# A change to a kernel

A Trainium2 kernel in raw Bass. Each change is traced through the code before it is run; then its result is given, and at the end why.

## The inputs

From the reference program:

~~~python
D_MODEL = 1024
BATCH = 1
SEQ = 256
DEPTH = 4
N_MIXERS = 3
EPS = 1e-6
SB_HEAD_DIM = 64
SB_HEADS = D_MODEL // SB_HEAD_DIM
Q_BLOCK = 128
CHUNK = 128
SG_WIDTH = D_MODEL
SG_GROUPS = 8
SG_HEAD_DIM = SG_WIDTH // SG_GROUPS
SSM_GROUP = 16
SSM_GROUPS = D_MODEL // SSM_GROUP
SSM_STATE = 64
DT_MIN = 1e-3
DT_MAX = 1e-1
D_FF = 2816
CONV_K = 3
N_A = (DEPTH + 2) // 3
N_B = (DEPTH + 1) // 3
N_C = DEPTH // 3
DEPTH_2 = 1
GRID_W = 64
CTX_LEN = 256
ROPE_THETA = 10000.0
V_HEAD_DIM = 128
QK_NOPE_DIM = 128
QK_ROPE_DIM = 64
Q_LORA_RANK = 256
KV_LORA_RANK = 256
MLA_HEADS = D_MODEL // (2 * V_HEAD_DIM)
MLA_WIDTH = MLA_HEADS * V_HEAD_DIM
QK_HEAD_DIM = QK_NOPE_DIM + QK_ROPE_DIM
HGRN_KEY_DIM = 128
HGRN_VAL_DIM = 128
HGRN_HEADS = D_MODEL // (2 * HGRN_VAL_DIM)
HGRN_WIDTH = HGRN_HEADS * HGRN_KEY_DIM
CHUNK_2 = 64
MIX_WIDTH = MLA_WIDTH + HGRN_HEADS * HGRN_VAL_DIM
IN_COLS = sum(IN_SIZES)
D_FF_2 = -(-8 * D_MODEL // (3 * 256)) * 256
_drawn_inputs = setup_inputs
def setup_inputs(seed=0):
    out = dict(first_inputs(seed))
    for name, value in second_inputs(seed + 1).items():
        if name != "x":
            out[name + "_2"] = value
    return out
def setup_inputs(seed=0):
    import zlib
    import numpy as np
    out = dict(_drawn_inputs(seed))
    spreads = {}
    factors = {'sg_norm_g': 2.915,
     'ssm_lam_re': 8.0,
     'ssm_log_dt': 2.725,
     'ssm_b_re': 3.581,
     'ssm_b_im': 3.573,
     'ssm_c_re': 3.613,
     'ssm_c_im': 3.474,
     'ffn_conv_b': 4.426,
     'ctx_2': 4.007,
     'g_norm_mix_2': 3.686,
     'g_norm_ffn_2': 3.736,
     'g_q_norm_2': 8.0,
     'w_uq_2': 2.977,
     'g_kv_norm_2': 8.0,
     'lb_fwd_2': 7.446,
     'lb_bwd_2': 8.0,
     'g_hgrn_norm_2': 8.0}
    for name, (base, spread) in spreads.items():
        noise = np.random.default_rng([zlib.crc32(name.encode()), seed]).standard_normal(out[name].shape)
        drawn = base * np.exp(spread * noise) if base else spread * noise
        out[name] = __import__('jax').numpy.asarray(drawn.astype(out[name].dtype))
    for name, factor in factors.items():
        out[name] = (out[name] * factor).astype(out[name].dtype)
    return out
~~~

## The kernel

This version passes the check below. Parts that the changes do not touch are left out, as marked.

~~~python
from contextlib import ExitStack
import numpy as np
import concourse.bass as bass
from concourse import mybir
F32 = mybir.dt.float32
R32 = mybir.dt.float32r
BF16 = mybir.dt.bfloat16
ALU = mybir.AluOpType
ACT = mybir.ActivationFunctionType
AX = mybir.AxisListType
P = 128
T = 256
D = 1024
KT = D // P
EPS = 1e-6
UNIT = 2048
RING = 3
# ... lines 18 to 23 left out
STARTS = [sum(n for _, n in PLAN[:i]) for i in range(len(PLAN) + 1)]
UNITS = STARTS[-1]
MODS = (STARTS[7], 8), (STARTS[14], 16)
def split_index(u):
    return u - sum(min(max(u - m, 0), n) for m, n in MODS)
def unit_of(s):
    for m, n in MODS:
# ... lines 31 to 33 left out
def is_mod(u):
    return any(m <= u < m + n for m, n in MODS)
# ... lines 36 to 38 left out
def vector_columns():
    at, n = {}, 0
    for name, k in (("norm_g", 4 * 2 * KT), ("final_norm_g", KT), ("sg_norm_g", KT), ("ssm_d", KT),
                    ("conv", 4 * 2 * FT * 4), ("b_mod", 6 * KT), ("g_mix", KT), ("g_ffn", KT),
# ... lines 43 to 48 left out
VC, NVEC = vector_columns()
CI, CNU, CNO, CON, CMK, CTR, CRT, CTB, CRO = 0, 128, 256, 384, 512, 640, 768, 832, 896
# ... lines 51 to 71 left out
def program(nc, wst, vec, cst, xin, sgw, sgb, sbc, ctxin, ropes, out):
    with ExitStack() as ctx:
        def sb(name, shape, dt=F32):
            return ctx.enter_context(nc.sbuf_tensor(name, shape, dt))
        def sem(name):
            return ctx.enter_context(nc.semaphore(name))
        raw = sb("raw", [P, RING, UNIT])
        whi = sb("whi", [P, RING, UNIT], R32)
        wlo = sb("wlo", [P, RING, UNIT], R32)
        XH = sb("XH", [P, KT, 2 * T], R32)
        XL = sb("XL", [P, KT, 2 * T], R32)
        HH = sb("HH", [P, 2, T], R32)
        HL = sb("HL", [P, 2, T], R32)
        XT = sb("XT", [P, KT, T])
        AR = sb("AR", [P, 20480])
        VEC = sb("VEC", [P, NVEC])
        CST = sb("CST", [P, NCST])
# ... lines 89 to 95 stand in the diff
        PS = ctx.enter_context(nc.psum_tensor("PS", [P, 8, 512], F32))
        def ar(off, *shape):
            n = int(np.prod(shape))
            v = AR[:, off:off + n]
            if len(shape) == 2:
                return v.rearrange("p (a b) -> p a b", b=shape[1])
            if len(shape) == 3:
                return v.rearrange("p (a b c) -> p a b c", b=shape[1], c=shape[2])
            return v
        ident, negU, negones, ones = (CST[:, o:o + P] for o in (CI, CNU, CNO, CON))
        tril = CST[:, CTR:CTR + P]
# ... lines 107 to 112 stand in the diff
        SG = ar(5120, 2, T)
        HID = ar(5632, 2, T)
        RMS = SM[:, 0:T]
        RSTD = SM[:, T:2 * T]
        B0 = 6144
        QK = ar(B0, 2 * KT, T)
        V = ar(B0 + 4096, 2, D)
        ZC = ar(B0 + 6144, 2, 768)
        EX = ar(B0 + 7680, 2, 768)
# ... lines 122 to 143 left out
        W5 = [[AR[:, 2048 * a + 512 * i:2048 * a + 512 * i + 512] for i in range(4)] for a in range(3)]
        def s5(i):
            return AR[:, B0 + 6144 + 32 * i:B0 + 6176 + 32 * i]
        Z5, E5, MAG, PH, NN, ARE, AIM, CFR, CFI, T0, T1, AER, AEI = (s5(i) for i in range(13))
        DEN, DENI = (MODV[:, 16 * i:16 * i + 16, :].rearrange("p a b -> p (a b)") for i in range(2))
        LR = VEC[:, VC["lam_re"]:VC["lam_re"] + 32]
        LI = VEC[:, VC["lam_im"]:VC["lam_im"] + 32]
        DT = VEC[:, VC["log_dt"]:VC["log_dt"] + 32]
        AR64, AI64, JRE, JIM, JA, JB, JC, JD = (SM[:, 32 * i:32 * i + 32] for i in range(8))
# ... lines 153 to 172 left out
        RT = [AR[0:64, MW + 2560:MW + 3584], AR[0:64, 4096:5120]]
        EQ = [ar(1024 * d, 4, T) for d in range(2)]
        W1, W2, W3 = (AR[:, 2048 + 1024 * i:3072 + 1024 * i] for i in range(3))
# ... lines 176 to 180 left out
        KA = [GL[d][:, 0] for d in range(2)]
        MX, NMX, PSM, PRS = (SM[:, 8 * i:8 * i + 8] for i in range(4))
        LBD = SM[:, 32:48].rearrange("p (d h r) -> p d h r", d=2, h=4)
        LBM, LBS, LBV, OML = (SM[:, 48 + 8 * i:56 + 8 * i].rearrange("p (d h) -> p d h", d=2) for i in range(4))
        EL = [SM[:, 80 + 16 * d:96 + 16 * d].rearrange("p (h c) -> p h c", c=4) for d in range(2)]
        names = ["const_in", "x_in", "sg_in", "s5_in", "w_hi", "w_lo", "w_used", "pp_taken", "sq_ready",
                 "norm_sum", "rms_ready", "rstd_ready", "xn_ready", "op_hi", "op_lo", "conv0", "conv1",
                 "silu_ready", "hid_ready", "hh_ready", "hl_ready", "acc_taken", "setup", "zc_ready",
                 "ex_ready", "ln_ready", "sp_ready", "wb_ready", "sc_ready", "c_ready", "o_ready",
# ... lines 190 to 196 stand in the diff
                 "scan_r", "exp_r", "kw_ready", "d1_ready", "e1_ready", "e2_ready", "qk_ready", "kwt", "kwt_out",
                 "s0_sum", "s_ready", "at_sum", "kd_sum", "at_out", "kd_out", "su_sum", "h_out", "h_sq", "h_sum",
                 "h_rms", "h_y"]
        S = {n: sem(n) for n in names}
        w_loaded = [sem(f"w_loaded{i}") for i in range(RING)]
        block = ctx.enter_context(nc.Block())
        @block.sync
        def _(sp):
            sp.dma_start(VEC[:, :], vec).then_inc(S["const_in"], 16)
            sp.dma_start(CST[:, :], cst).then_inc(S["const_in"], 16)
            sp.dma_start(XT[:, :, :], xin).then_inc(S["x_in"], 16)
            for u in range(RING):
                sp.dma_start(raw[:, u, :], wst[u]).then_inc(w_loaded[u], 16)
            def load(u0, j, it=None):
                u = u0 + j
                before = u - RING
                step = 0 if it is None else it * RING
                if is_mod(before):
                    sp.wait_ge(S["w_used"], before + 1 + step)
                else:
                    sp.wait_ge(S["w_lo"], split_index(before) + 1 + step)
                    if before in RAW_USED:
                        sp.wait_ge(S["w_used"], before + 1)
                src = wst[u] if it is None else wst[bass.ds(u + step, 1)].squeeze(0)
                sp.dma_start(raw[:, u % RING, :], src).then_inc(w_loaded[u % RING], 16)
            def loads(u0, u1):
                n = (u1 - u0) // RING if not any(u0 <= u + RING < u1 for u in RAW_USED) else 0
                if n > 1:
                    with sp.Fori(0, n) as it:
                        for j in range(RING):
                            load(u0, j, it)
                    u0 += n * RING
                for u in range(u0, u1):
                    load(u, 0)
            cuts = [RING] + sorted([m + RING for m, _ in MODS] + [m + n + RING for m, n in MODS] + [IN0 + RING])\
# ... lines 232 to 237 left out
        def limit(u):
            return next((split_index(m) for m, _ in MODS if u < m), split_index(UNITS))
        @block.scalar
        def _(act):
            t = Tally()
            def split_hi(s, it=None):
                u, r = unit_of(s), s % RING
                step = 0 if it is None else it
                act.wait_ge(w_loaded[u % RING], 16 * (u // RING + 1) + 16 * step)
                if s >= RING:
                    act.wait_ge(S["w_used"], unit_of(s - RING) + 1 + RING * step)
                act.activation(whi[:, r, :], raw[:, u % RING, :], ACT.Copy).then_inc(S["w_hi"], 1)
# ... lines 250 to 253 left out
            def used(u, step=0):
                act.wait_ge(S["w_used"], u + 1 + step)
# ... lines 256 to 265 left out
            def norm(shift=None, at=0):
                rms()
                for k in range(KT):
# ... lines 269 to 272 left out
                    else:
                        sh = MODV[:, shift[0] + k, shift[1]:shift[1] + 1]
# ... lines 275 to 290 left out
            def ffn(layer, conv=True, aside=None, tail=None):
                u0, q0, up0, hid0 = t.u, t.pp, t.up, t.hid
                def up(j, it=None):
                    k = 0 if it is None else it
                    u = u0 + 2 + 3 * (j // 2 - 1) + j % 2 if j >= 2 else u0 + j
                    act.wait_ge(S["w_used"], u + 1 + 3 * k)
                    if conv:
                        for i in range(2):
                            c = VC["conv"] + (layer * FT + j) * 8 + 4 * i
                            w2 = VEC[:, c + 2:c + 3] if it is None else VEC[:, bass.ds(it * 16 + c + 2, 1)]
                            cb = VEC[:, c + 3:c + 4] if it is None else VEC[:, bass.ds(it * 16 + c + 3, 1)]
# ... lines 302 to 305 left out
                        act.activation(SG[:, j % 2, :], CA[:, j % 2, 1, :], ACT.Silu).then_inc(S["silu_ready"], 1)
                    else:
                        act.activation(SG[:, j % 2, :], PS[:, 4 + (q0 + j) % 2, T:2 * T], ACT.Silu)\
                            .then_inc(S["silu_ready"], 1)
                def hidden(h, it=None):
                    k = 0 if it is None else it
                    act.wait_ge(S["hid_ready"] if conv else S["pp_taken"], (up0 if conv else q0) + 2 * h + 2 + 2 * k)
                    if h > 0:
                        act.wait_ge(S["w_used"], u0 + 2 + 3 * h + 3 * k)
                    act.activation(HH[:, :, :], HID, ACT.Copy).then_inc(S["hh_ready"], 1)
                if not conv:
                    act.preload_act_table(ACT.Silu)
# ... lines 318 to 382 left out
            def gating():
# ... lines 384 to 392 left out
                act.activation(SM[:, 2:4], SM[:, 0:2], ACT.Sqrt, bias=vcol("eps", 0), scale=1.0 / D)\
# ... lines 394 to 396 left out
                    used(t.u)
                    act.activation(GU[:, 2 * n:2 * n + 2, :],
                                   PS[:, 4 + t.pp % 2, :].rearrange("p (a b) -> p a b", a=2),
                                   ACT.Gelu_apprx_tanh).then_inc(S["pp_taken"], 1)
                    t.u += 1
                    t.pp += 1
                for n in range(4):
                    act.wait_ge(S["gy_ready"], n + 1)
                    act.activation(XH[:, 2 * n:2 * n + 2, 0:T], GU[:, 2 * n:2 * n + 2, :], ACT.Copy)\
# ... lines 406 to 411 stand in the diff
                    act.activation(tab, tab, ACT.Sin, scale=6.283185).then_inc(S["s5_table"], 1)
            def state_space():
                for n in range(4):
                    ahead(t.u)
                    used(t.u)
                    if n == 0:
                        act.wait_ge(S["s5_moved"], 1)
                    act.activation(U5[:, 2 * n:2 * n + 2, :],
                                   PS[:, 4 + t.pp % 2, :].rearrange("p (a b) -> p a b", a=2), ACT.Copy)\
# ... lines 421 to 426 stand in the diff
                    y = U5[:, :, 64 * c:64 * c + 64]
                    act.activation(y, y, ACT.Gelu_apprx_tanh).then_inc(S["gelu5"], 1)
                    act.wait_ge(S["gelu5"], c + 1)
                    act.activation(XH[:, :, 64 * c:64 * c + 64], y, ACT.Copy).then_inc(S["op_hi"], 1)
                t.op += 4
                def ready(mp):
                    for j in (2 * mp, 2 * mp + 1):
                        ahead(t.u)
                        used(t.u)
# ... lines 436 to 442 left out
            def last_mixer():
# ... lines 444 to 499 left out
                for i in range(6):
# ... lines 501 to 511 left out
                    for _ in range(2 if i < 4 else 0):
                        item(n)
                        n += 1
                act.wait_ge(S["mla_om"], 8)
                for i in range(2):
                    step()
                    b = wide(t.wide)
                    for s in range(2):
                        a = act.activation(GK[1][:, s, 2 * i:2 * i + 2, :], PS[:, b:b + 2, s * T:(s + 1) * T], ACT.Copy)
# ... lines 521 to 526 stand in the diff
                act.wait_ge(S["wide_taken"], t.wide)
                for d in range(2):
                    act.activation(GK[d], GK[d], ACT.Sigmoid).then_inc(S["sig_ready"], 1)
                act.preload_act_table_set("natural_log_exp_and_others")
                for d in range(2):
                    act.wait_ge(S["f_ready"], d + 1)
                    act.activation(GL[d], GK[d], ACT.Ln).then_inc(S["lf_ready"], 1)
                for d in range(2):
                    act.wait_ge(S["scan_r"], d + 1)
# ... lines 536 to 545 left out
                t.u = sum(MODS[1])
                ahead(t.u)
                act.wait_ge(S["h_out"], 1)
                act.activation(W2, PS[:, 0:2, :].rearrange("p a b -> p (a b)"), ACT.Square).then_inc(S["h_sq"], 1)
                act.wait_ge(S["h_sum"], 1)
                act.activation(W3, PS[:, 2:4, :].rearrange("p a b -> p (a b)"), ACT.Sqrt, bias=vcol("eps", 0),
                               scale=1.0 / P).then_inc(S["h_rms"], 1)
                act.wait_ge(S["h_y"], 3)
                act.activation(XH[:, 4:8, 0:T], W1.rearrange("p (h t) -> p h t", h=4), ACT.Copy)\
                    .then_inc(S["op_hi"], 1)
# ... lines 556 to 562 stand in the diff
            squares(lambda mp: None)
            norm()
            attention()
            norm()
            ffn(0)
            norm()
            act.dma_start(GW, sgw).then_inc(S["sg_in"], 16)
            act.dma_start(GB, sgb).then_inc(S["sg_in"], 16)
            gating()
# ... lines 572 to 595 left out
        def _(dve):
            t = Tally()
            def split_lo(s, it=None):
                u, r = unit_of(s), s % RING
                step = 0 if it is None else it
                dve.wait_ge(S["w_hi"], s + 1 + RING * step)
                dve.tensor_tensor(wlo[:, r, :], raw[:, u % RING, :], whi[:, r, :].bitcast(F32), ALU.subtract)\
# ... lines 603 to 607 left out
            def used(u):
                dve.wait_ge(S["w_used"], u + 1)
# ... lines 610 to 617 left out
            def norm(g, src=XT, shift=None, at=0):
                rstd()
                for k in range(KT + 1):
# ... lines 621 to 623 left out
                    if k >= 1:
# ... lines 625 to 627 left out
                        else:
                            dve.wait_ge(S["op_hi"], t.op + k)
                            sh = MODV[:, shift[0] + m, shift[1]:shift[1] + 1]
                            dve.scalar_tensor_tensor(XL[:, m, at:at + T], XN[:, m, :], sh,
                                                     XH[:, m, at:at + T].bitcast(F32), ALU.add, ALU.subtract)\
                                .then_inc(S["op_lo"], 1)
                t.op += KT
            def norm_stream(name):
                rstd()
                for k in range(KT):
# ... lines 638 to 648 stand in the diff
                dve.scalar_tensor_tensor(MODG[:, i], sc, 1.0, g, ALU.add, ALU.mult).then_inc(S["mod_gain"], 1)
            def gain(i):
                return lambda k: vcol("norm_g", i * KT + k)
            def mod_gain(i, s):
                return lambda k: MODG[:, i, k, s:s + 1]
            def residual():
                for mp in range(4):
                    ahead(t.u)
                    used(t.u)
# ... lines 658 to 662 left out
            def ffn(layer, conv=True, aside=None):
                u0, q0, up0, hid0 = t.u, t.pp, t.up, t.hid
                def up(j, it=None):
                    k = 0 if it is None else it
                    bank = PS[:, 4 + (q0 + j) % 2, :].rearrange("p (a b) -> p a b", a=2)
                    if conv:
                        dve.wait_ge(S["conv0"], up0 + j + 1 + 2 * k)
                        for back in (1, 2):
                            for i in range(2):
                                c = VC["conv"] + (layer * FT + j) * 8 + 4 * i + 2 - back
                                w = VEC[:, c:c + 1] if it is None else VEC[:, bass.ds(it * 16 + c, 1)]
                                y = CA[:, j % 2, i, back:T]
                                ins = dve.scalar_tensor_tensor(y, bank[:, i, 0:T - back], w, y, ALU.mult, ALU.add)
# ... lines 676 to 683 left out
                    else:
# ... lines 685 to 687 left out
                        dve.tensor_tensor(HID[:, j % 2, :], bank[:, 0, :], SG[:, j % 2, :], ALU.mult)\
# ... lines 689 to 712 left out
                for mp in range(4):
# ... lines 714 to 716 left out
                    else:
                        for m in (2 * mp, 2 * mp + 1):
                            ins = dve.scalar_tensor_tensor(XT[:, m, :], PS[:, mp, (m % 2) * T:(m % 2 + 1) * T],
                                                           MODV[:, 5 * KT + m, 0:1], XT[:, m, :],
# ... lines 721 to 749 left out
            def gating():
# ... lines 751 to 758 left out
                for c in range(2):
                    dve.tensor_tensor_reduce(GJ[:, c, :], GV[:, c, :], GV[:, c, :], 1.0, 0.0, ALU.mult, ALU.add,
                                             SM[:, c:c + 1]).then_inc(S["gss_ready"], 1)
                dve.wait_ge(S["grms_ready"], 1)
                dve.reciprocal(SM[:, 4:6], SM[:, 2:4]).then_inc(S["grstd_ready"], 1)
                dve.wait_ge(S["grstd_ready"], 1)
                for c in range(2):
                    dve.tensor_scalar(GV[:, c, :], GV[:, c, :], SM[:, 4 + c:5 + c], None, ALU.mult)\
# ... lines 767 to 769 left out
                for g in range(8):
                    if g % 2 == 0:
                        dve.wait_ge(S["mix_ready"], g // 2 + 1)
                    dve.scalar_tensor_tensor(
                        GS[:, g, :].rearrange("p (c t) -> p c t", c=2),
                        PS[:, g // 2, (g % 2) * T:(g % 2 + 1) * T].rearrange("p (c t) -> p c t", c=2),
                        vcol("sg_norm_g", g), GB[:, g, :].unsqueeze(1).broadcast_to([P, 2, P]),
# ... lines 777 to 798 left out
                dve.wait_ge(S["s5_turned"], 1)
                dve.wait_ge(S["s5_clear"], 1)
                for i, b in enumerate((BRE, BIM)):
                    for q in range(4):
                        r = slice(32 * q, 32 * q + 32)
                        dve.tensor_copy(b[r, :, q % 2, :],
                                        PS[r, 2 * i:2 * i + 2, :].rearrange("p a (k n) -> p (a k) n", n=P))\
                            .then_inc(S["s5_b"], 1)
            def state_space():
# ... lines 808 to 813 stand in the diff
                        link(dve.memset(SM[:, 64:128], 0.0))
                    if n == 1:
                        turned()
                    t.u += 1
                    t.pp += 1
                dve.wait_ge(S["s5_moved"], 1)
                t.u += MODS[0][1]
                def tables(s):
                    return (AR[:, B0 + 2048 * i + 512 * (s % 4):B0 + 2048 * i + 512 * (s % 4) + 512] for i in range(3))
                def halves(v):
                    return v.rearrange("p (a b) -> p a b", a=2)
                def products(s):
                    wk, b = W5[s % 3], 2 * (s % 2)
                    tc, ts, _ = tables(s)
                    dve.wait_ge(S["bu_ready"], s + 1)
                    if s >= 3:
                        dve.wait_ge(S["y5_ready"], s - 2)
# ... lines 831 to 835 left out
                def scans(s):
# ... lines 837 to 840 left out
                    if s >= 4:
                        dve.wait_ge(S["jump"], 2 * (s - 3))
# ... lines 843 to 851 left out
                    dve.scalar_tensor_tensor(wk[2], wk[3], -1.0, ts, ALU.mult, ALU.mult)\
                        .then_inc(S["rot_ready"], 1)
                    if s < 12:
# ... lines 855 to 857 left out
                        ins.then_inc(S["jump_parts"], 1)
                        dve.wait_ge(S["jump_parts"], s + 1)
                        dve.tensor_tensor(JRE[:, c8], JA[:, c8], JB[:, c8], ALU.subtract).then_inc(S["jump"], 1)
                        dve.tensor_tensor(JIM[:, c8], JC[:, c8], JD[:, c8], ALU.add).then_inc(S["jump"], 1)
                def outputs(c):
                    tok = slice(64 * c, 64 * c + 64)
                    dve.wait_ge(S["y5_ready"], 4 * c + 4)
# ... lines 865 to 867 left out
                    ins.then_inc(S["y5_sum"], 1)
# ... lines 869 to 871 left out
                for st in range(17):
                    if st < 16:
                        products(st)
                    if st >= 1:
                        scans(st - 1)
                    if st >= 6 and st % 4 == 2:
                        outputs(st // 4 - 1)
                    if st >= 7 and st % 4 == 3:
                        lows(st // 4 - 1)
                outputs(3)
# ... lines 882 to 888 stand in the diff
                    dve.wait_ge(S["glu_sig"], j + 1)
                    dve.tensor_tensor(CA[:, j % 2, 0, :], PS[:, 4 + t.pp % 2, 0:T], SG[:, j % 2, :], ALU.mult)\
                        .then_inc(S["pp_taken"], 1)
                    dve.wait_ge(S["pp_taken"], t.pp + 1)
                    dve.tensor_tensor(XT[:, j, :], XT[:, j, :], CA[:, j % 2, 0, :], ALU.add)\
                        .then_inc(S["glu_mul"], 1)
                    t.u += 1
                    t.pp += 1
            def last_mixer():
                raw_lb = VEC[:, VC["lb_fwd"]:VC["lb_fwd"] + 16].rearrange("p (d h r) -> p d h r", d=2, h=4)
                link(dve.tensor_tensor(LBM, raw_lb[:, :, :, 0], raw_lb[:, :, :, 1], ALU.max))
                link(dve.tensor_tensor(LBD[:, :, :, 0], raw_lb[:, :, :, 0], LBM, ALU.subtract))
                dve.tensor_tensor(LBD[:, :, :, 1], raw_lb[:, :, :, 1], LBM, ALU.subtract).then_inc(S["lb_d"], 1)
                dve.wait_ge(S["lb_e"], 1)
                link(dve.tensor_tensor(LBS, LBD[:, :, :, 0], LBD[:, :, :, 1], ALU.add))
                link(dve.reciprocal(LBS, LBS))
                link(dve.tensor_tensor(LBV, LBD[:, :, :, 0], LBS, ALU.mult))
                link(dve.tensor_scalar(OML, LBV, -1.0, 1.0, ALU.mult, ALU.add))
                for _ in range(2):
                    ahead(t.u)
                    t.u += 1
# ... lines 910 to 923 left out
                def b4(v):
                    return v.unsqueeze(1).broadcast_to([64, 4, T])
# ... lines 926 to 954 left out
                for i in range(6):
                    ahead(t.u)
                    t.u += 1
                    for _ in range(2 if i < 4 else 1):
                        item(n)
                        n += 1
                for i in range(2):
                    ahead(t.u)
                    t.u += 1
                dve.wait_ge(S["op_hi"], t.op + 1)
                dve.wait_ge(S["mla_om"], 8)
# ... lines 966 to 971 stand in the diff
                    dve.wait_ge(S["sig_ready"], d + 1)
                    for h in range(4):
                        g = GK[d][:, :, h, :]
                        ins = dve.tensor_scalar(g, g, OML[:, d, h:h + 1], LBV[:, d, h:h + 1], ALU.mult, ALU.add)
                    ins.then_inc(S["f_ready"], 1)
                for d in range(2):
                    dve.wait_ge(S["lf_ready"], d + 1)
                    link(dve.tensor_scalar(GK[d], GK[d], -1.0, 1.0, ALU.mult, ALU.add))
                    t1 = W1.rearrange("p (h t) -> p h t", h=4)
# ... lines 981 to 1001 left out
                    for tt, at in ((W2, mid), (W3, end)):
                        ins = dve.tensor_tensor(tt.rearrange("p (c t) -> p c t", t=CH), b,
                                                b[:, :, at:at + 1].broadcast_to([P, 16, CH]), ALU.subtract)
# ... lines 1005 to 1012 left out
                    dve.tensor_tensor(GK[d][:, 0], W3.rearrange("p (h t) -> p h t", h=4), GK[d][:, 0], ALU.mult)\
                        .then_inc(S["qk_ready"], 1)
                    dve.wait_ge(S["qk_ready"], d + 1)
                kwt = W1, W2
                for d in range(2):
                    dve.wait_ge(S["kwt"], d + 1)
                    dve.tensor_copy(kwt[d], PS[:, 4 + 2 * d:6 + 2 * d, :].rearrange("p a b -> p (a b)"))\
                        .then_inc(S["kwt_out"], 1)
                for d in range(2):
# ... lines 1022 to 1029 stand in the diff
                n = 0
                for i in range(4):
                    for d in range(2):
                        c = 3 - i if d else i
                        r = slice(64 * (c % 2), 64 * (c % 2) + 64)
                        n += 1
                        mask = CST[r, CTB:CTB + CH] if d else tril[r, r]
                        dve.wait_ge(S["at_sum"], n)
                        a4 = lambda v: v.rearrange("p (h t) -> p h t", h=4)
                        for rows, cols in quarters(d):
                            rr = slice(r.start + rows.start, r.start + rows.stop)
                            w = cols.stop - cols.start
                            ins = dve.tensor_tensor(a4(ATS[rr, d, c % 2, :])[:, :, cols], a4(PS[rr, 2 + d, 0:256])[:, :, cols],
                                                    mask[rows, cols].unsqueeze(1).broadcast_to([CH // 2, 4, w]),
# ... lines 1044 to 1069 left out
                for mp in range(4):
                    ahead(t.u)
                    used(t.u)
                    for m in (2 * mp, 2 * mp + 1):
                        b = PS[:, 4 + t.pp % 2, (m % 2) * T:(m % 2 + 1) * T]
                        ins = dve.scalar_tensor_tensor(XT[:, m, :], b, MODV[:, 2 * KT + m, 0:1], XT[:, m, :],
# ... lines 1076 to 1081 left out
            dve.tensor_copy(IDB[:, :], ident).then_inc(S["setup"], 1)
# ... lines 1083 to 1114 left out
        @block.tensor
        def _(pe):
            t = Tally()
            def product(dst, stat, mov, first, last, **kw):
                (sh, sl), (mh, ml) = stat, mov
                pe.matmul(dst, sh, mh, start=first, stop=False, **kw)
                pe.matmul(dst, sh, ml, start=False, stop=False, **kw)
                return pe.matmul(dst, sl, mh, start=False, stop=last, **kw)
            def w(slot, a, b):
# ... lines 1124 to 1140 stand in the diff
                t.pp += 1
                return 4 + (t.pp - 1) % 2
            def operand(first, k, per=1):
                if first and k % per == 0:
                    pe.wait_ge(S["op_lo"], t.op + k // per + 1)
            def unit_ready(u):
                pe.wait_ge(S["w_lo"], split_index(u) + 1)
                return split_index(u) % RING
            def features(first=False, per=1):
# ... lines 1150 to 1156 left out
                mm.then_inc(S["w_used"], 1)
                t.u += 1
            def tokens(first=False):
# ... lines 1160 to 1166 left out
                mm.then_inc(S["w_used"], 1)
# ... lines 1168 to 1182 left out
            def ffn(aside=None):
                u0, q0, hid0 = t.u, t.pp, t.hid
                def up(j, it=None):
# ... lines 1186 to 1190 left out
                    slot = split_index(u) % RING
# ... lines 1192 to 1197 left out
                    mm.then_inc(S["w_used"], 1)
                def down(h, it=None, last=False):
# ... lines 1200 to 1205 left out
                    slot = split_index(u) % RING
# ... lines 1207 to 1212 left out
                    mm.then_inc(S["w_used"], 1)
# ... lines 1214 to 1234 left out
            def attention():
# ... lines 1236 to 1243 left out
                for p in range(10):
                    if p < 8:
# ... lines 1246 to 1248 left out
                        for i in range(2):
                            rows = slice(64 * i, 64 * i + 64)
                            b = PS[:, 2 * r + i, :]
                            q, k = QK[rows, p, :], QK[rows, KT + p, :]
# ... lines 1253 to 1300 left out
            def last_mixer():
# ... lines 1302 to 1308 left out
                def unit(kind, first=False):
# ... lines 1310 to 1325 left out
                    mm.then_inc(S["w_used"], 1)
# ... lines 1327 to 1345 left out
                rw = raw[:, t.u % RING, :]
                for h in range(QHEADS):
                    for part, rows in ((0, P), (1, 64)):
                        for k in range(2):
                            c = 512 + 768 * k + (P * h if part == 0 else 512 + 64 * h)
                            mm = pe.matmul(PS[0:rows, 2 * part + h // 2, (h % 2) * T:(h % 2 + 1) * T],
                                           rw[:, c:c + rows], CQ[:, k, :], start=(k == 0), stop=(k == 1))
                mm.then_inc(S["w_used"], 1)
                t.u += 1
                pe.wait_ge(w_loaded[t.u % RING], 16 * (t.u // RING + 1))
                rw = raw[:, t.u % RING, :]
                for i in range(4):
# ... lines 1358 to 1367 left out
                    mm.then_inc(S["kv_part"] if i < 3 else S["w_used"], 1)
# ... lines 1369 to 1376 left out
                def item(i):
# ... lines 1378 to 1387 left out
                    if 1 <= i < 9:
# ... lines 1389 to 1392 left out
                        for k in range(4):
                            mm = pe.transpose(PS[:, 2, k * P:(k + 1) * P], PB[:, j % 2, k * P:(k + 1) * P], ident)
# ... lines 1395 to 1402 left out
                            mm = pe.matmul(PS[:, 3, 0:P], V2[:, k, h * P:(h + 1) * P],
                                           PT[:, j % 2, k * P:(k + 1) * P], start=(k == 0), stop=(k == 3))
                        mm.then_inc(S["mla_o"], 1)
                n = 0
                for i in range(6):
                    unit("one" if i < 4 else "both")
                    for _ in range(2 if i < 4 else 1):
                        item(n)
                        n += 1
# ... lines 1412 to 1431 stand in the diff
                    for h in range(4):
                        for blk in range(2):
                            mm = pe.matmul(PS[:, 2 + d, h * P:(h + 1) * P],
# ... lines 1435 to 1441 stand in the diff
                for i in range(4):
                    for d in range(2):
                        c = 3 - i if d else i
                        r = slice(64 * (c % 2), 64 * (c % 2) + 64)
# ... lines 1446 to 1451 stand in the diff
                                query = slice(tok.start + cols.start, tok.start + cols.stop)
                                mm = pe.matmul(
                                    PS[r.start + rows.start:r.start + rows.stop, 2 + d,
                                       h * CH + cols.start:h * CH + cols.stop],
                                    KA[d][:, h, key], QA[d][:, h, query], start=True, stop=True)
                        mm.then_inc(S["at_sum"], 1)
                        if i < 3:
                            for h in range(4):
                                mm = pe.matmul(PS[r, 4 + d, h * P:(h + 1) * P], GK[d][:, 0, h, tok], ident,
# ... lines 1461 to 1487 left out
            def state_space():
                pe.wait_ge(S["s5_xb"], 4)
                pe.wait_ge(S["acc_taken"], t.acc)
                for i, xb in enumerate((XBR, XBI)):
                    for k in range(KT):
                        for j in range(2):
                            pos = 8 * (k // 2) + 4 * j + 2 * (k % 2)
                            src = xb[:, pos:pos + 2, :].rearrange("p r n -> p (r n)")
                            mm = pe.matmul(PS[64 * j:64 * j + 64, 2 * i + k // 4, (k % 4) * P:(k % 4 + 1) * P],
                                           src, ident, start=True, stop=True)
# ... lines 1498 to 1503 left out
                for st in range(18):
                    if st < 16:
                        c, qd, b = st // 4, st % 4, 2 * (st % 2)
                        if st >= 2:
                            pe.wait_ge(S["bu_mult"], st - 1)
                        for j in range(2):
                            rows = slice(64 * j, 64 * j + 64)
                            for kk in range(2):
                                k = 2 * qd + kk
                                for e in range(2):
                                    o = (2 * kk + e) * 64
                                    for ri, bm in ((0, BRE), (T, BIM)):
# ... lines 1516 to 1523 stand in the diff
                        pe.wait_ge(S["rot_ready"], s + 1)
                        pe.wait_ge(S["x5_ready"], s + 1)
                        if c >= 2 and qd == 0:
                            pe.wait_ge(S["y5_sum"], c - 1)
                        for pos in range(8):
                            k, q = 2 * qd + (pos // 2) % 2, 2 * (pos // 4) + pos % 2
                            dst = PS[32 * q:32 * q + 32, 4 + c % 2, 64 * k:64 * k + 64]
                            col = slice(64 * pos, 64 * pos + 64)
                            for i, (cm, x5) in enumerate(((CRE, 0), (CRE, 2), (CIM, 1), (CIM, 3))):
# ... lines 1533 to 1538 stand in the diff
                    features()
                    features()
                    if mp >= 1:
                        sums(mp - 1)
# ... lines 1543 to 1549 stand in the diff
            ffn()
            gating()
            ffn()
            state_space()
            ffn()
            attention()
            def context():
                for mp in range(4):
                    sums(mp)
# ... lines 1559 to 1565 left out
        def _(pool):
# ... lines 1567 to 1571 left out
            def discretize():
                big = 12582912.0
                pool.wait_ge(S["op_lo"], 5 * KT + 4)
                def b64(v):
                    return v.unsqueeze(2).broadcast_to([P, 32, 64])
                def b16(v):
                    return v.unsqueeze(2).broadcast_to([P, 32, 16])
# ... lines 1579 to 1585 left out
                link(pool.tensor_tensor(PHT, b64(PH), rt.unsqueeze(1).broadcast_to([P, 32, 64]), ALU.mult))
# ... lines 1587 to 1600 left out
                for _ in range(8):
# ... lines 1602 to 1625 left out
                link(pool.memset(AR[:, B0 + 8192:B0 + 10240], 0.0))
# ... lines 1627 to 1635 left out
                link(pool.memset(AR[:, 4096:6144], 0.0))
# ... lines 1637 to 1642 left out
                pool.memset(AR[:, B0 + 10240:B0 + 14336], 0.0).then_inc(S["s5_clear"], 1)
            discretize()
            for st in range(17):
                if st < 16:
                    wk = W5[st % 3]
                    pool.wait_ge(S["bu_mult"], st + 1)
                    pool.tensor_tensor(wk[0], wk[0], wk[1], ALU.add)
                    pool.tensor_tensor(wk[2], wk[2], wk[3], ALU.subtract).then_inc(S["v_ready"], 1)
                if st >= 1:
                    s = st - 1
                    wk = W5[s % 3]
                    tc = AR[:, B0 + 512 * (s % 4):B0 + 512 * (s % 4) + 512]
                    ts = AR[:, B0 + 2048 + 512 * (s % 4):B0 + 2048 + 512 * (s % 4) + 512]
                    pool.wait_ge(S["rot_ready"], s + 1)
                    if s < 12:
                        pool.wait_ge(S["jump_parts"], s + 1)
                    pool.tensor_tensor(wk[1], wk[1], ts, ALU.mult)
                    pool.tensor_tensor(wk[3], wk[3], tc, ALU.mult).then_inc(S["x5_ready"], 1)
# ... lines 1661 to 1672 left out
def kernel(**inputs):
# ... lines 1674 to 1683 left out
    stream = [unit_pairs(a["sb_w_qkv"][0]), unit_pairs(a["sb_w_o"][0]), ffn[0],
              unit_pairs(sg[:, D:]), unit_pairs(sg[:, :D]), unit_pairs(a["sg_w_o"][0]), ffn[1],
              unit_pairs(a["ssm_w_in"][0]), mod[:MODS[0][1]], unit_pairs(glu), ffn[2],
# ... lines 1687 to 1689 left out
    rows = lambda w: w.reshape(-1, P, w.shape[1]).transpose(1, 0, 2).reshape(P, -1)
# ... lines 1691 to 1693 left out
    stream += [col(256, 256), col(0, 256), col(1088, 512),
               _np.concatenate([rows(win[:, 512:576]), rows(uq)], axis=1)[None], rows(ukv)[None],
               col(576, 512), col(1600, 512), col(2112, 512), col(2624, 512),
               mod[MODS[0][1]:], unit_pairs(a["w_out_2"][0]), unit_ffn(a["w_up_2"][0], a["w_gate_2"][0], a["w_down_2"][0])]
# ... lines 1698 to 1726 left out
    cst = _np.concatenate([
        _np.eye(P), -1.0 * (i[:, None] >= i[None, :]), -_np.ones((P, P)), _np.ones((P, P)),
        _np.where(i[:, None] < i[None, :], 0.0, -1e30), tri,
        _np.broadcast_to(_np.arange(64), (P, 64)), 1.0 * (i[:, None] % 64 >= _np.arange(64)[None, :]),
        swap], axis=1).astype(_np.float32)
    arrays = {
# ... lines 1733 to 1735 left out
        "sgb": _np.broadcast_to(a["sg_b"][0], (P, 8, P)),
# ... lines 1737 to 1751 left out
~~~

## The check

Each version is built for the chip and then run in the instruction-level simulator with its race detector on. The run must end, and the outputs must be finite and agree with the reference within bounds. A version can fail by a data race, a semaphore race, a deadlock, NaN or inf, wrong values, a read of memory that it has not written, or a refusal by the build. The simulator fills memory that was never written with NaN and refuses most reads of bytes that still belong to an earlier tile.

## Change 1, to the kernel above

~~~diff
--- before.py
+++ after.py
@@ -89,7 +89,6 @@
         MKB = sb("MKB", [P, P], BF16)
         IDB = sb("IDB", [P, P], BF16)
         ZB = sb("ZB", [P, 512], BF16)
-        SCV = sb("SCV", [P, 2 * KT])
         MODV = sb("MODV", [P, 6 * KT, 2])
         MODG = sb("MODG", [P, 2, KT, 2])
         SM = sb("SM", [P, 512])
@@ -107,6 +106,8 @@
         rt = CST[:, CRT:CRT + 64]
         def vcol(name, i):
             return VEC[:, VC[name] + i:VC[name] + i + 1]
+        SCP = SM[:, 256:512].rearrange("p (k s) -> p k s", s=32)
+        MROW = AR[:, 2048:2560], AR[:, 4096:4608], AR[:, 4096:4608]
         XN = ar(0, KT, T)
         SQ = ar(2048, KT, T)
         CA = ar(4096, 2, 2, T)
@@ -190,7 +191,7 @@
                  "qkv_ready", "gv_ready", "gss_ready", "grms_ready", "grstd_ready", "gvn_ready", "mix_ready",
                  "gs_ready", "gu_ready", "gtril", "gy_ready", "glu_sig", "glu_mul", "link", "s5_step", "s5_dt", "s5_den", "s5_moved", "s5_clear",
                  "s5_angle", "s5_table", "s5_xb", "s5_turned", "s5_b", "bu_ready", "bu_mult", "v_ready", "scan_ready",
-                 "rot_ready", "x5_ready", "jump", "jump_parts", "y5_ready", "y5_sum", "gelu5", "silu_c", "mod_vec",
+                 "rot_ready", "x5_ready", "jump", "jump_parts", "y5_ready", "y5_sum", "gelu5", "silu_c", "scp_nil", "mod_rows", "mod_sum", "mod_vec",
                  "ctx_in", "mod_gain", "normed", "wide_taken", "csq", "csum", "crms", "crinv", "cnormed",
                  "kv_part", "q_out", "rot", "roped", "mla_s", "mla_mx", "mla_p", "mla_pn", "mla_t", "mla_pt",
                  "mla_o", "mla_om", "lb_d", "lb_e", "lb_v", "hg_ready", "sig_ready", "f_ready", "lf_ready",
@@ -406,6 +407,10 @@
                         .then_inc(S["op_hi"], 1)
                     t.op += 1
                 residual()
+            def silu_c(n):
+                act.wait_ge(S["scp_nil"], n)
+                act.activation(SCP[:, :, 0:2], VEC[:, VC["c"]:VC["c"] + 2 * KT].rearrange("p (k s) -> p k s", s=2),
+                               ACT.Silu).then_inc(S["silu_c"], 1)
             def sines():
                 for i, tab in enumerate((TS, TC)):
                     act.wait_ge(S["s5_angle"], i + 1)
@@ -421,6 +426,7 @@
                         .then_inc(S["pp_taken"], 1)
                     t.u += 1
                     t.pp += 1
+                silu_c(1)
                 t.u += MODS[0][1]
                 for c in range(4):
                     act.wait_ge(S["y5_sum"], c + 1)
@@ -521,6 +527,7 @@
                     a.then_inc(S["wide_taken"], 1)
                     t.wide += 1
                 act.activation(HG, HG, ACT.Silu).then_inc(S["hg_ready"], 1)
+                silu_c(2)
                 for k in range(4):
                     a = act.activation(XH[:, k, 0:T], QN[:, k, :], ACT.Copy)
                 a.then_inc(S["op_hi"], 1)
@@ -556,7 +563,6 @@
                 t.op += 2
                 residual()
             act.wait_ge(S["const_in"], 32)
-            act.activation(SCV[:, :], VEC[:, VC["c"]:VC["c"] + 2 * KT], ACT.Silu).then_inc(S["silu_c"], 1)
             act.activation(DT, DT, ACT.Exp).then_inc(S["s5_dt"], 1)
             ahead(0)
             act.wait_ge(S["x_in"], 16)
@@ -638,11 +644,18 @@
                     dve.scalar_tensor_tensor(XT[:, k, :], XT[:, k, :], vcol(name, k), RSTD, ALU.mult, ALU.mult)\
                         .then_inc(S["normed"], 1)
                 t.normed += KT
-            def modulated(i, bank, a, b):
-                dve.tensor_tensor(MODV[:, a:b, :], PS[:, bank, 2 * a:2 * b].rearrange("p (a b) -> p a b", b=2),
-                                  VEC[:, VC["b_mod"] + a:VC["b_mod"] + b].unsqueeze(2).broadcast_to([P, b - a, 2]),
+            def modulation_rows(n, bank):
+                if n:
+                    dve.wait_ge(S["mod_sum"], n)
+                dve.tensor_copy(MROW[n], PS[:, bank, :]).then_inc(S["mod_rows"], 1)
+            def modulated(n, bank):
+                dve.wait_ge(S["mod_sum"], n + 1)
+                dve.tensor_tensor(MODV[:, 16 * n:16 * n + 16, :].rearrange("p (q c) r -> p q c r", c=4),
+                                  PS[:, bank, 0:32].rearrange("p (c q r) -> p q c r", q=4, r=2),
+                                  VEC[:, VC["b_mod"] + 16 * n:VC["b_mod"] + 16 * n + 16]
+                                  .rearrange("p (q c) -> p q c", c=4).unsqueeze(3).broadcast_to([P, 4, 4, 2]),
                                   ALU.add).then_inc(S["mod_vec"], 1)
-                dve.wait_ge(S["mod_vec"], i + 1)
+            def modulated_gain(i):
                 sc = MODV[:, (3 * i + 1) * KT:(3 * i + 2) * KT, :]
                 name = ("g_mix", "g_ffn")[i]
                 g = VEC[:, VC[name]:VC[name] + KT].unsqueeze(2).broadcast_to([P, KT, 2])
@@ -808,6 +821,7 @@
                 for n in range(4):
                     ahead(t.u)
                     if n == 0:
+                        dve.memset(SCP, 0.0).then_inc(S["scp_nil"], 1)
                         dve.wait_ge(S["s5_xb"], 4)
                         dve.tensor_copy(AR64, AER)
                         dve.tensor_copy(AI64, AEI).then_inc(S["s5_moved"], 1)
@@ -882,7 +896,10 @@
                 lows(3)
                 t.op += 4
                 dve.wait_ge(S["w_used"], sum(MODS[0]))
-                modulated(0, 7, 0, 16)
+                modulation_rows(0, 7)
+                modulated(0, 7)
+                dve.wait_ge(S["mod_vec"], 1)
+                modulated_gain(0)
                 ahead(t.u)
                 for j in range(KT):
                     ahead(t.u)
@@ -966,6 +983,7 @@
                 for k in range(4):
                     ins = dve.tensor_tensor(XL[:, k, 0:T], QN[:, k, :], XH[:, k, 0:T].bitcast(F32), ALU.subtract)
                 ins.then_inc(S["op_lo"], 1)
+                dve.memset(SCP, 0.0).then_inc(S["scp_nil"], 1)
                 link(dve.memset(M64, 1.0))
                 link(dve.memset(M64.rearrange("p (a b) -> p a b", b=CH)[:, :, 0:1], 0.0))
                 for d in range(2):
@@ -1022,8 +1040,12 @@
                     dve.wait_ge(S["s0_sum"], d + 1)
                     dve.tensor_copy(ST[:, d].rearrange("p h v -> p (h v)"), PS[:, 2 + d, :])\
                         .then_inc(S["s_ready"], 1)
-                dve.wait_ge(S["w_used"], sum(MODS[1]))
-                modulated(1, 0, 16, 48)
+                for n in (1, 2):
+                    dve.wait_ge(S["w_used"], MODS[1][0] + 8 * n)
+                    modulation_rows(n, n - 1)
+                    modulated(n, 5 + n)
+                dve.wait_ge(S["mod_vec"], 3)
+                modulated_gain(1)
                 t.u = sum(MODS[1])
                 ahead(t.u)
                 link(dve.memset(ATS, 0.0))
@@ -1124,17 +1146,21 @@
                 return whi[:, slot, a:b], wlo[:, slot, a:b]
             def x(k, a=0, b=T):
                 return XH[:, k, a:b], XL[:, k, a:b]
-            def modulation(bank):
-                u = t.u
-                pe.wait_ge(w_loaded[u % RING], 16 * (u // RING + 1))
-                for m in range(2):
-                    f = 2 * (u - MODS[0][0] if u < sum(MODS[0]) else u - MODS[1][0] + MODS[0][1]) + m
-                    for k in range(KT):
-                        mm = pe.matmul(PS[:, bank, 2 * f:2 * f + 2],
-                                       raw[:, u % RING, k * 256 + m * P:k * 256 + m * P + P],
-                                       SCV[:, 2 * k:2 * k + 2], start=(k == 0), stop=(k == KT - 1))
+            def modulation(g, bank):
+                pe.wait_ge(w_loaded[t.u % RING], 16 * (t.u // RING + 1))
+                for k in range(KT):
+                    mm = pe.matmul(PS[32 * (g // 2):32 * (g // 2) + 32, bank, (g % 2) * 256:(g % 2) * 256 + 256],
+                                   SCP[:, k, :], raw[:, t.u % RING, k * 256:(k + 1) * 256],
+                                   start=(k == 0), stop=(k == KT - 1))
                 mm.then_inc(S["w_used"], 1)
                 t.u += 1
+            def modulation_turned(n, bank):
+                pe.wait_ge(S["mod_rows"], n + 1)
+                rows = ident.rearrange("p (q r) -> p q r", r=32)[:, :, 0:2]
+                for c in range(4):
+                    mm = pe.matmul(PS[:, bank, 8 * c:8 * c + 8], MROW[n][:, c * P:(c + 1) * P], rows,
+                                   start=True, stop=True)
+                mm.then_inc(S["mod_sum"], 1)
             def fresh_bank():
                 if t.pp >= 2:
                     pe.wait_ge(S["pp_taken"], t.pp - 1)
@@ -1412,20 +1438,18 @@
                 for i in range(2):
                     unit("both")
                 pe.wait_ge(S["wide_taken"], t.wide)
-                for _ in range(7):
-                    modulation(0)
+                pe.wait_ge(S["silu_c"], 2)
                 for d in range(2):
-                    if d:
-                        for _ in range(6):
-                            modulation(0)
+                    for g in range(6 * d, 6 * d + 6):
+                        modulation(g % 8, g // 8)
                     pe.wait_ge(S["kw_ready"], d + 1)
                     for blk in range(2):
                         for h in range(4):
                             mm = pe.transpose(PS[:, 4 + 2 * d + blk, h * P:(h + 1) * P],
                                               GK[d][:, 1, h, blk * P:(blk + 1) * P], ident)
                     mm.then_inc(S["kwt"], 1)
-                for _ in range(3):
-                    modulation(0)
+                for g in range(12, 16):
+                    modulation(g % 8, g // 8)
                 kwt = W1, W2
                 for d in range(2):
                     pe.wait_ge(S["kwt_out"], d + 1)
@@ -1435,7 +1459,8 @@
                                            kwt[d][:, blk * 512 + h * P:blk * 512 + (h + 1) * P],
                                            HV[:, 2 + blk, h * P:(h + 1) * P], start=(blk == 0), stop=(blk == 1))
                     mm.then_inc(S["s0_sum"], 1)
-                pe.wait_ge(S["mod_vec"], 2)
+                for n in (1, 2):
+                    modulation_turned(n, 5 + n)
                 kw = dict(skip_group_check=True)
                 for b in range(2):
                     pe.matmul(PS[:, b, :], ZB[:, 0:P], ZB[:, :], start=True, stop=False, **kw)
@@ -1446,6 +1471,7 @@
                         tok = slice(CH * c, CH * c + CH)
                         if i == 0:
                             pe.wait_ge(S["s_ready"], 2)
+                            pe.wait_ge(S["mod_vec"], 3)
                         for h in range(4):
                             for rows, cols in quarters(d):
                                 key = slice(tok.start + rows.start, tok.start + rows.stop)
@@ -1516,8 +1542,10 @@
                                         mm = pe.matmul(PS[:, b + j, ri + o:ri + o + 64], bm[rows, k, e, :],
                                                        U5[rows, k, 64 * c:64 * c + 64], start=True, stop=True)
                         mm.then_inc(S["bu_ready"], 1)
-                    if st % 2 and t.u < sum(MODS[0]):
-                        modulation(7)
+                    if st == 1:
+                        pe.wait_ge(S["silu_c"], 1)
+                    if st % 2 and st < 16:
+                        modulation(st // 2, 7)
                     if st >= 2:
                         s = st - 2
                         c, qd, wk = s // 4, s % 4, W5[s % 3]
@@ -1533,6 +1561,7 @@
                                 mm = pe.matmul(dst, cm[:, 8 * qd + pos, :], wk[x5][:, col], start=(i == 0),
                                                stop=(i == 3))
                         mm.then_inc(S["y5_ready"], 1)
+                modulation_turned(0, 7)
                 for c in range(4):
                     pe.wait_ge(S["op_lo"], t.op + c + 1)
                 for mp in range(4):
@@ -1543,7 +1572,6 @@
                 sums(3)
                 t.op += 4
             pe.wait_ge(S["setup"], 3)
-            pe.wait_ge(S["silu_c"], 1)
             for mp in range(4):
                 sums(mp)
             attention()
~~~

### Trace

1. The hunks, in order.
- Buffers: `SCV` goes. `SCP` = SM columns 256:512 seen as [P, 8, 32]. `MROW` = AR 2048:2560, then AR 4096:4608 twice.
- Semaphores: `scp_nil`, `mod_rows` and `mod_sum` are added.
- ACT: new `silu_c(n)`, called with 1 in `state_space` after the U5 copies and with 2 in `last_mixer` after the `HG` Silu. The startup SCV Silu goes.
- DVE: `modulation_rows`, `modulated` and `modulated_gain`. SCP memsets stand in `state_space` (n == 0) and in `last_mixer` (after the XL subtracts). The consumers are rewritten for n = 0 (bank 7) and n = 1, 2 (banks 0, 1, turned into 6, 7).
- PE: `modulation(g, bank)` with a 32-column stationary operand, `modulation_turned`, new waits on `silu_c` and `mod_vec`, and the startup `silu_c` wait removed.

2. Does the new layout give the same feature order? Unit g holds features 2g and 2g+1 and writes partitions 32*(g//2) to +32, columns (g%2)*256 onward. g=0: partitions 0:32, columns 0:256. g=5: partitions 64:96, columns 256:512. g=7: partitions 96:128, columns 256:512. With q = g//2 and c = 2*(g%2)+m, the feature is 2g+m = 4q+c. The turn takes MROW columns c*128:(c+1)*128 as stationary and `ident` columns 32q+r, r in 0:2, as moving, so output column 8c+2q+r holds row 32q+r. `PS[:, bank, 0:32].rearrange("p (c q r) -> p q c r", q=4, r=2)` and `MODV[...] "(q c) r"` agree with that, as does the bias `(q c)`. The order is right.

3. Are the operands legal and fully written? The stationary `SCP[:, k, :]` is [128, 32] and the moving operand is [128, 256]. The output is 32 partitions at a start of 0/32/64/96, which the Trainium skill's TensorE page gives as the legal column tiles, and 1 KiB within one 2 KiB bank. Columns 2:32 of SCP are zero from the memset, so all 128 rows of the bank are finite. A `start=True` for g odd clears the bits of its quadrant and bank, but the g even group in that quadrant has already ended with `stop=(k == KT - 1)`, and only bits are cleared, so its sums survive.

4. SCP aliases `RSTD = SM[:, T:2 * T]`. Who still reads RSTD at the first memset? The printed RSTD reader in `norm_stream` is DVE, and `norm` computes its products on DVE too; some of its lines are left out. The memset in `state_space` stands later on the DVE queue, behind `ahead`. AR64 to JD end at SM 256, and `memset(SM[:, 64:128])` does not reach SCP. No overlap appears in the printed lines.

5. First use, counts run by hand. DVE at n=0: memset, `scp_nil`=1. ACT finishes its four U5 copies, then `wait_ge(scp_nil, 1)` and Silu, `silu_c`=1. PE at st=1 waits for `silu_c` 1, then runs `modulation(0, 7)`; st=15 gives g=7. `st < 16` keeps 16 and 17 out, so eight units run. Does anything that DVE needs before its memset depend on ACT's `silu_c(1)`? The memset precedes even `wait_ge(S["s5_xb"], 4)`, while `silu_c(1)` comes after all U5 copies. No cycle here.

6. The turn for n=0. DVE waits for `w_used` sum(MODS[0]), copies bank 7 to MROW[0], `mod_rows`=1. PE waits for 1, writes bank 7 columns 0:32, `mod_sum`=1. DVE waits for 1 and reads, `mod_vec`=1. MROW[0] is W5[1][0], and DVE has already run `outputs(3)`, which waits for `y5_ready` 16, covering every step. PE reaches the turn after its 18 steps without needing DVE's GLU work. This closes.

7. Second use, in `last_mixer`: can `scp_nil` reach 2 in time? ACT issues in order:
`act.activation(HG, HG, ACT.Silu).then_inc(S["hg_ready"], 1)`
`silu_c(2)`, which begins `act.wait_ge(S["scp_nil"], n)` with n=2
then `a = act.activation(XH[:, k, 0:T], QN[:, k, :], ACT.Copy)` for four k, and `a.then_inc(S["op_hi"], 1)`.
DVE issues in order:
`dve.wait_ge(S["op_hi"], t.op + 1)`
`dve.wait_ge(S["mla_om"], 8)`
four subtracts `QN[:, k, :] - XH[:, k, 0:T]`, `op_lo`+1
then `dve.memset(SCP, 0.0).then_inc(S["scp_nil"], 1)`.
The DVE wait before the memset asks for the `op_hi` increment that ACT raises only after passing the `scp_nil` wait.

8. Could another increment of either semaphore break that ring? `scp_nil` is a new name, so unchanged lines cannot raise it. The diff has two sites, one for n == 0 in `state_space` (value 1) and this memset (value 2). `state_space` runs once, so the value stands at 1 here. For `op_hi`, DVE waits for `t.op + 1` precisely to read XH as written by these four copies: the subtract forms XL from QN and XH. An earlier `op_hi` increment satisfying it would mean that the subtract reads XH before it is written. Some `t.op` bookkeeping is in left-out lines, but the printed pairing of one ACT increment with `t.op + 1` is complete.

9. Can queue reordering free it? The Trainium skill describes ACT and DVE as strict FIFO queues, so neither the memset nor the XH copies move ahead of the waits written before them. ACT stands at `scp_nil` >= 2 with value 1, and DVE stands at `op_hi`. PE then stands at `pe.wait_ge(S["silu_c"], 2)` with value 1, and no engine can raise anything that matters. The ring holds on every schedule.

10. The remaining places, briefly. For n=1, 2, `w_used` is awaited at MODS[1][0]+8 and +16, matching 16 units split as g 0..7 in bank 0 and 8..15 in bank 1. MROW[1] and MROW[2] share bytes, but the second copy waits for `mod_sum` 2, which follows the first turn's reads: `if n: dve.wait_ge(S["mod_sum"], n)` with n=2. Banks 6 and 7 held the `kwt` transposes of d=1, and PE passed `kwt_out` 2 before the turns. The zeroing matmuls on banks 0 and 1 follow the last turn, whose `mod_rows` wait of 3 follows both copies. These would hold, though execution does not get there.

11. Weighing. The layout, the operands and the first use hold. The one fault found is the two-engine ring in `last_mixer`: ACT waits for a memset that DVE queues behind ACT's own later `op_hi`. It is certain and comes before any output is written, with nothing earlier in the printed lines failing. The forecast is a deadlock.

Verdict before the run: it deadlocks (chance of passing: 3 in 100).

### Result

The version deadlocked.

~~~text
DeadlockException: Deadlock detected!
simulate(): machine quiescent with 17 timeline(s) still parked — deadlock:
  core 0 I-10235: parked on SemWait { wait: SyncWait { sync_type: semaphore, id: 166, ant_name: Some("silu_c"), wait_mode: sem_ge_imm, wait_value: Some(2), wait_reg: None }, receive_overhead_ns: 12 }
  core 0 I-11474: parked on SemWait { wait: SyncWait { sync_type: semaphore, id: 96, ant_name: Some("barrier_Pool_Activation_PE_DVE_SP_gather"), wait_mode: sem_ge_imm, wait_value: Some(4), wait_reg: None }, receive_overhead_ns: 8 }
  core 0 I-11489: parked on SemWait { wait: SyncWait { sync_type: semaphore, id: 106, ant_name: Some("w_used"), wait_mode: sem_ge_reg, wait_value: None, wait_reg: Some("SP_tmp_216") }, receive_overhead_ns: 0 }
  core 0 I-1588: parked on SemWait { wait: SyncWait { sync_type: semaphore, id: 167, ant_name: Some("scp_nil"), wait_mode: sem_ge_imm, wait_value: Some(2), wait_reg: None }, receive_overhead_ns: 8 }
[cut]
~~~

## Trying a fix

Step 7 found this ring: I-1588 parked on `scp_nil` 2 is its ACT side, and I-10235 on `silu_c` 2 is the PE wait behind it; the message is cut. ACT must raise `op_hi` before waiting, so `silu_c(2)` moves below the `XH` copies, leaving DVE's order alone.

~~~diff
--- before.py
+++ after.py
@@ -528,8 +528,8 @@
                     t.wide += 1
                 act.activation(HG, HG, ACT.Silu).then_inc(S["hg_ready"], 1)
-                silu_c(2)
                 for k in range(4):
                     a = act.activation(XH[:, k, 0:T], QN[:, k, :], ACT.Copy)
                 a.then_inc(S["op_hi"], 1)
+                silu_c(2)
                 act.wait_ge(S["wide_taken"], t.wide)
                 for d in range(2):
~~~

ACT now raises `op_hi` first, DVE subtracts, clears `SCP` and raises `scp_nil` to 2, then ACT raises `silu_c` to 2 and PE starts the second modulation. DVE needs ACT again only at `sig_ready`, which follows. The risk is a fault that the stop hid: an overlap of `SCP`, `MROW` or banks 1, 6 and 7 with something whose placement is left out, such as `M64`. The printed counts and banks fit, so a pass is likely. Chance of passing: 84 in 100.

The patched version passed the check.

The run confirms that the ring is gone and that the counts, aliases and banks after it hold in the simulator; the patched version was not run on a chip. The patch cures the fault and keeps the whole change. "ACT must raise `op_hi` before waiting" is too strong: DVE's memset could instead stand before its `op_hi` wait.

## Why change 1 failed

The deciding rule comes from the code, with the Trainium skill's PSUM page: ScalarE and VectorE queues are strict FIFO, so a wait holds back every increment written after it on that queue. Before the change SCV was filled once at startup, with no wait on DVE, and stayed in its own buffer. A chip would hang on the same two waits (not run).

The trace in hindsight. The forecast was right, by the right cause; steps 7 to 9 decided it. The message confirms the ACT and PE waits; DVE's wait is not in its uncut part and rests on the code. Recounted, these hold: `st=15` gives g = 7, `outputs(3)` waits for 16, `mod_rows` reaches 3 at n = 2, and the `w_used` targets are `MODS[1][0]` plus 8 and 16. Step 4 rested partly on left-out lines for the readers of `RSTD`, and step 8 partly on left-out `t.op` bookkeeping. The patched version supports steps 2, 3, 6 and 10 in the simulator: it keeps their layout, aliases and turns.

To carry over. When a change adds a handshake between two in-order engines, list for each new wait what its producer must itself wait for earlier on its queue, and check that none of it is raised, directly or through another engine, only by something later on the waiting engine's queue. Repeat this at every call site, since here the first use was sound and the second was not.
